# A change to a kernel

A Trainium2 kernel in raw Bass. Each change is traced through the code before it is run; then its result is given, and at the end why.

## The inputs

From the reference program:

~~~python
D_MODEL = 1024
BATCH = 1
SEQ = 1024
DEPTH = 1
DEC_BATCH = 8
DEC_SEQ = 16
PAST_LEN = 512
CHUNK = 64
HEAD_DIM = 64
N_HEADS = D_MODEL // HEAD_DIM
H_B = (5 * N_HEADS) // 16
H_C = (5 * N_HEADS) // 16
H_A = N_HEADS - H_B - H_C
D_MIX = N_HEADS * HEAD_DIM
D_IN = 3 * D_MIX + H_A
BAND_CHUNKS = 8
BAND = BAND_CHUNKS * CHUNK
REL_CLIP = 128
N_REL = 2 * REL_CLIP + 1
Q_BLOCK = 128
N_GROUPS = 4
EXPERTS_PER_GROUP = 4
N_EXPERTS = N_GROUPS * EXPERTS_PER_GROUP
TOP_K = 2
D_EXPERT = D_MODEL // 4
D_PLE = 256
FORGET_BIAS = 2.0
EPS = 1e-6
ATTN_SCALE = HEAD_DIM ** -0.5
NEG_INF = -1e30
kernel_name = 'streaming_hybrid_fox_band_stickbreak_hmoe'
~~~

The reference program's inputs, by name, type and shape:

~~~text
x_prompt: float32 [1, 1024, 1024]
x_sample: float32 [8, 16, 1024]
p_prompt: float32 [1, 1, 1024, 256]
p_sample: float32 [1, 8, 16, 256]
cache_a_k: float32 [1, 8, 512, 6, 64]
cache_a_v: float32 [1, 8, 512, 6, 64]
cache_a_logf: float32 [1, 8, 512, 6]
cache_b_k: float32 [1, 8, 512, 5, 64]
cache_b_v: float32 [1, 8, 512, 5, 64]
cache_c_k: float32 [1, 8, 512, 5, 64]
cache_c_v: float32 [1, 8, 512, 5, 64]
norm_mix: float32 [1, 1024]
w_in: float32 [1, 1024, 3078]
b_f: float32 [1, 6]
g_qa: float32 [1, 64]
g_ka: float32 [1, 64]
g_qb: float32 [1, 64]
g_kb: float32 [1, 64]
rel_bias: float32 [1, 5, 257]
g_mix_out: float32 [1, 1024]
w_out: float32 [1, 1024, 1024]
norm_ffn: float32 [1, 1024]
w_router_group: float32 [1, 1024, 4]
b_router_group: float32 [1, 4]
w_router_expert: float32 [1, 1024, 16]
b_router_expert: float32 [1, 16]
w_exp_gate: float32 [1, 16, 1024, 256]
w_exp_up: float32 [1, 16, 1024, 256]
w_exp_down: float32 [1, 16, 256, 1024]
w_ple: float32 [1, 256, 1024]
norm_ple: float32 [1, 1024]
w_ple_gate: float32 [1, 1024, 1024]
~~~

## The kernel

This version passes the check below. Parts that the changes do not touch are left out, as marked.

~~~python
from contextlib import ExitStack
import concourse.bass as bass
from concourse import mybir
F32 = mybir.dt.float32
F32R = mybir.dt.float32r
BF16 = mybir.dt.bfloat16
ACT = mybir.ActivationFunctionType
ALU = mybir.AluOpType
AX = mybir.AxisListType
ds = bass.ds
P = 128
D = 1024
KD = D // P
SEQ = 1024
NB, TS = 8, 16
PAST = 512
TOK = SEQ + NB * TS
NT = TOK // P
QT = SEQ // P
H, HD = 16, 64
HA, HB, HC = 6, 5, 5
# ... lines 22 to 24 left out
EXT = 768
PT = PAST // P
NE, NG, EG, DE = 16, 4, 4, 256
DP = 256
ROWS = 104
BS = 2 * ROWS
BLOCKS = (2 * TOK - NE) // BS + NE
PAIRS = (BLOCKS + 1) // 2
# ... lines 33 to 39 stand in the diff
SCALE = HD ** -0.5
def wait(e, sem, count, own=None):
# ... lines 42 to 44 left out
    if own is not None and not isinstance(count, int):
        e.sem_inc(own, 1)
class Steps:
    def __init__(self, e, sem, base, own=None):
        self.e, self.sem, self.base, self.n, self.own = e, sem, base, 0, own
    def then(self, ins):
        self.n += 1
        ins.then_inc(self.sem, 1)
        wait(self.e, self.sem, self.base + self.n, self.own)
# ... lines 54 to 83 left out
def fill_matrices(pool, c, s):
# ... lines 85 to 88 left out
        s.then(pool.affine_select(out=v, in_=v, compare_op=op, fill=fill, base=base,
                                  pattern=pattern, channel_multiplier=mult))
# ... lines 91 to 104 left out
    rows = c["block_rows"]
# ... lines 106 to 118 left out
def causal_scores(pe, c, score, qT, kT, q):
    two = range(2)
# ... lines 121 to 123 left out
    for lo in range(0, P * (q + 1), 512):
        hi = min(lo + 512, P * (q + 1))
        for e in two:
            rows = slice(HD * e, HD * e + HD)
# ... lines 128 to 130 left out
def projection(nc, c, a, dram, h, early):
    with ExitStack() as ctx:
        sb = lambda n, s, d=F32: ctx.enter_context(nc.sbuf_tensor(n, s, d))
        ps = lambda n, s: ctx.enter_context(nc.psum_tensor(n, s, F32))
        used = []
        def sem(n):
            used.append(ctx.enter_context(nc.semaphore(n)))
            return used[-1]
        two = range(2)
# ... lines 140 to 145 left out
        ZS, XS, QS = 4, 3, 4
# ... lines 147 to 153 left out
        late = h[:, 4:4 + XS, :].rearrange("p g n -> p (g n)")
        stage = [late[:, SEQ * u:SEQ * u + SEQ].rearrange("p (k n) -> p k n", k=KD) for u in range(XS)]
        biasx = late[0:HB, 0:EXT]
        cp = late[0:HA, 0:2 * SEQ].rearrange("h (i n) -> h i n", i=2)
# ... lines 158 to 177 left out
        tp = score[:, 0, :].rearrange("p (u n) -> p u n", u=2)
# ... lines 179 to 239 left out
        with nc.Block() as block:
# ... lines 241 to 409 left out
            def _(act):
# ... lines 411 to 420 left out
                def rows(n):
# ... lines 422 to 495 left out
            def _(dve):
# ... lines 497 to 515 left out
                def scale_heads(U):
# ... lines 517 to 527 left out
                    for i, (lo, hi) in enumerate(((0, na), (na, nh))):
                        if lo < hi:
                            part = row[:, HD * lo:HD * hi].rearrange("p (h d) -> p h d", d=HD)
                            ins = dve.tensor_tensor(part, part, gk[:, i, :].unsqueeze(1).to_broadcast([P, hi - lo, HD]), ALU.mult)
# ... lines 532 to 634 left out
    for half in range(2):
# ... lines 636 to 639 left out
def sample_values(pe, out, pt_new, pt_past, v, cv):
    both = v[:, QT, :].unsqueeze(1).to_broadcast([P, 2, HD])
    pe.matmul(out.rearrange("p (e d) -> p e d", d=HD), pt_new, both, start=True, stop=False, skip_group_check=True)
    for kt in range(PT):
        for j in range(NB // 2):
            rows = slice(2 * TS * j, 2 * TS * j + 2 * TS)
# ... lines 646 to 655 left out
def norm_heads(dve, row, sm, gmo, m2):
    for g, (h0, nh) in enumerate(GROUPS):
        cols = slice(HD * h0, HD * (h0 + nh))
        ins = dve.scalar_tensor_tensor(out=m2[:, cols], in0=row[:, cols], scalar=sm[:, g:g + 1], in1=gmo[:, cols],
                                       op0=ALU.mult, op1=ALU.mult)
    return ins
def heads(nc, c, a, dram, merged, released, early, late, mixw):
    name = "heads_"
    with ExitStack() as ctx:
        sb = lambda n, s, d=F32: ctx.enter_context(nc.sbuf_tensor(name + n, s, d))
        ps = lambda n, s: ctx.enter_context(nc.psum_tensor(name + n, s, F32))
        def sem(n):
            released.append(ctx.enter_context(nc.semaphore(name + n)))
            return released[-1]
        two = range(2)
# ... lines 671 to 683 left out
        spare = lambda i, n: early["ring"][:, NT * 2 * HD + P * i:NT * 2 * HD + P * (i + n)]
# ... lines 685 to 691 left out
        tp = ps("turn", [P, 2, 512])
# ... lines 693 to 698 left out
        for g, (h0, nh) in enumerate(pairs):
            if nh == 2:
                tiles = [(q, q) for q in ([0, 7, 3, 6, 2, 5, 1, 4] if band(g) else [7, 6, 5, 4, 0, 3, 1, 2] if forget(g) else [7, 0, 6, 1, 5, 2, 4, 3])]
            else:
                tiles = [(7, 0), (6, 1), (5, 2), (4, 3)]
# ... lines 704 to 758 left out
        with nc.Block() as block:
            @block.sync
            def _(sp):
                def load_tokens(g):
# ... lines 763 to 769 left out
                    else:
                        for t, src in ((qT, j), (kT, KD + j)):
                            for e in two:
                                rows = dram["qkT"][src, HD * (h0 % 2):HD * (h0 % 2) + HD, :]
# ... lines 774 to 776 left out
                    for e in range(nh):
                        if forget(g):
                            load_forget_bias(sp, dram, h0 + e, bias[u][:, e, :], bias_loaded[u])
                        elif band(g):
                            at = P * EXT * (h0 + e - HA)
                            rows = bass.AP(dram["bias"].tensor, at + P - 1, [[EXT - 1, P], [1, PAST + P]])
# ... lines 783 to 832 left out
            def _(pe):
                ident, identb = c["ident"], c["identb"]
                def scores(U):
# ... lines 836 to 846 left out
                    rows = lambda e: slice(HD * e, HD * e + HD)
# ... lines 848 to 852 left out
                    if not prompt(U):
# ... lines 854 to 859 left out
                        for e in parts(U):
                            for j in range(NB // 2):
                                some = slice(2 * TS * j, 2 * TS * j + 2 * TS)
# ... lines 863 to 869 left out
                    for i in two:
                        for e in parts(U):
                            some = keys(U, e)[4 * i:4 * i + 4]
# ... lines 873 to 894 left out
                def values(U):
# ... lines 896 to 903 left out
                    at = {b: x for x, b in enumerate(blocks[U])}
# ... lines 905 to 989 left out
            def _(dve):
# ... lines 991 to 1034 left out
                def write(U):
# ... lines 1036 to 1056 left out
                    rows = op[:, s, P:2 * P].rearrange("p (e d) -> p e d", d=HD)
# ... lines 1058 to 1064 left out
                    elif soft(U):
                        ins = dve.tensor_tensor(out(q[0]), rows, by.unsqueeze(2).to_broadcast([P, nh, HD]), ALU.mult)
# ... lines 1067 to 1069 left out
                for x in range(NU + 2):
# ... lines 1071 to 1089 left out
                    if x == NU - 2:
                        dve.wait_ge(mixw["gmo_loaded"], 16)
                        dve.wait_ge(mixw["m_scale"], 1)
                        norm_heads(dve, merged[:, 0, :], mixw["sm"][:, 0, :], mixw["gmo"], mixw["m2"]).then_inc(mixw["m_normed"], 1)
# ... lines 1094 to 1097 left out
def over_tile_steps(e, step):
# ... lines 1099 to 1102 left out
        step(2 * m + 1, 1, m)
    step(NT - 1, 0, NT // 2)
# ... lines 1105 to 1111 stand in the diff
        sem = lambda n: ctx.enter_context(nc.semaphore("mix_" + n))
        two = range(2)
        w_out, w_low, w_r, b_r, gmo, gff, gcol = (mixw[n] for n in ("w_out", "w_low", "w_r", "b_r", "gmo", "gff", "gcol"))
# ... lines 1115 to 1121 left out
        mT = [mixw["mT"]] + [pair_mT[n % 2][:, :, :] for n in range(1, NT)]
        mT_low = [mixw["mT_low"]] + [pair_low[n % 2][:, :, :] for n in range(1, NT)]
        hT = sb("hT", [P, KD, P])
# ... lines 1125 to 1131 stand in the diff
        x_loaded = [sem(f"x_loaded{u}") for u in two]
        act_chain, m_scale, m_normed, m_turned = (mixw[n] for n in ("act_chain", "m_scale", "m_normed", "m_turned"))
# ... lines 1134 to 1153 left out
        with nc.Block() as block:
            @block.sync
            def _(sp):
# ... lines 1157 to 1162 left out
                sp.dma_start(g_ple[:, :], a["norm_ple_cols"]).then_inc(gate_loaded, 16)
                for n in range(NT):
                    if n + 2 < NT:
                        load(n + 2)
# ... lines 1167 to 1172 stand in the diff
            def _(pe):
                def turn(src, dst, ready, copied, n, done):
# ... lines 1175 to 1231 left out
            def _(act):
                def scale_heads(n):
                    wait(act, m_normed, n - 1)
                    group_scale(act, c, merged[:, n, :], sq, sm[:, n % 2, :], act_chain, 6 * n)
                    act.sem_inc(m_scale, 1)
# ... lines 1237 to 1248 left out
                def copies(src, dst, turned, free, count, n, done):
                    for half in two:
                        act.wait_ge(turned, 2 * n + half + 1)
                        wait(act, free, count)
                        act.activation(dst[:, 4 * half:4 * half + 4, :].rearrange("p j n -> p (j n)"), src[:, half, :],
                                       ACT.Copy).then_inc(done, 1)
# ... lines 1255 to 1276 left out
            def _(dve):
                def norm_merged(n):
                    dve.wait_ge(m_scale, n + 1)
                    wait(dve, m_turned, 2 * n)
                    norm_heads(dve, merged[:, n, :], sm[:, n % 2, :], gmo, m2[n]).then_inc(m_normed, 1)
                def norm_rows(n):
                    dve.wait_ge(h_scale, n + 1)
                    wait(dve, x_stored[n % 2], 16 * (n // 2))
# ... lines 1285 to 1341 left out
            def _(pool):
# ... lines 1343 to 1347 left out
                pool.iota(counts_i["lane"][:, :], pattern=[[0, 1]], base=0, channel_multiplier=1).then_inc(iotas, 1)
# ... lines 1349 to 1358 left out
                pool.memset(zeros[:, :], 0.0).then_inc(zero_made, 1)
                pool.wait_ge(zero_made, 1)
                spread = zeros[:, :].unsqueeze(1).to_broadcast([ROWS, 4, D // 4])
                for j in range(4 * LEAST_PAIRS, 4 * PAIRS):
                    pool.dma_start(dram["grouped"][j * ROWS:(j + 1) * ROWS, :].rearrange("p (i n) -> p i n", i=4), spread)\
                        .then_inc(zeroed, 16)
# ... lines 1365 to 1371 stand in the diff
        sem = lambda n: ctx.enter_context(nc.semaphore("moe_" + n))
        two = range(2)
        U32 = mybir.dt.uint32
        LATE = NT - EARLY_PLE
        SB2 = 2 * SLOTBLOCKS
        FT = DE // P
# ... lines 1378 to 1383 stand in the diff
        spare = lambda lo, n: taken[:, lo:lo + n]
        t16, M1, M2 = (spare(NT * NE * i, NT * NE).rearrange("p (n g e) -> p n g e", n=NT, g=NG) for i in range(3))
        M, pos = (spare(NT * NE * i, NT * NE).rearrange("p (n e) -> p n e", n=NT) for i in (3, 4))
        cmp = spare(NT * NE * 5, NT * NE).rearrange("p (e n) -> p e n", e=NE)
        M12 = spare(NT * NE, 2 * NT * NE).rearrange("p (k n e) -> p k n e", k=2, n=NT)
# ... lines 1389 to 1391 left out
        before = sb("before", [P, NE + 1])
        first_two = sb("first_two", [P, 2, NE])
        owner_two = sb("owner_two", [P, 2])
        bown = sb("bown", [P, SLOTBLOCKS])
        half_ = sb("half", [P, 1])
        slotf, part = (sb(n, [P, 2, NT]) for n in ("slotf", "part"))
        part_i = sb("part_i", [P, 2, NT], mybir.dt.int32)
        part_b, row_b = (sb(n, [P, 2, NT], BF16) for n in ("part_b", "row_b"))
# ... lines 1400 to 1419 stand in the diff
        turned_x = sb("xT", [P, 2 * KD * BS])
        xT = [turned_x[:, KD * BS * u:KD * BS * u + KD * BS].rearrange("p (k n) -> p k n", k=KD) for u in two]
        half_words = lambda lo, n: turned_x[:, lo:lo + n // 2].bitcast(BF16)
        at_row = half_words(0, 2 * NT * ROWS).rearrange("p (k n r) -> p k n r", k=2, n=NT)
        at_part = half_words(NT * ROWS, 2 * NT * SB2).rearrange("p (k n b) -> p k n b", k=2, n=NT)
# ... lines 1425 to 1430 stand in the diff
        hid_high, hid_low = (sb(n, [P, FT * BS], F32R) for n in ("hid_high", "hid_low"))
# ... lines 1432 to 1438 stand in the diff
        hT_low = [hT_both[:, 2 * D + D * u:3 * D + D * u].rearrange("p (k n) -> p k n", k=KD) for u in two]
        wg_high = [sb(f"wg_high{i}", [P, KD, 512], F32R) for i in two]
        ssq = sb("ssq", [P, NT])
        rstd = sb("rstd", [P, NT])
# ... lines 1443 to 1449 stand in the diff
        chosen = sem("chosen")
        counted = sem("counted")
        owned = sem("owned")
        two_owned = sem("two_owned")
# ... lines 1454 to 1459 stand in the diff
        split_high = sem("split_high")
# ... lines 1461 to 1477 left out
        y_stored = sem("y_stored")
# ... lines 1479 to 1485 stand in the diff
        late_loaded = [sem(f"late_loaded{i}") for i in range(LATE)]
        pled_half = sem("pled_half")
        ple_copied = sem("ple_copied")
# ... lines 1489 to 1524 left out
        with nc.Block() as block:
            @block.sync
            def _(sp):
                def step(b, u, m, last):
                    if last != "past":
                        e = sp.value_load(owner[0:1, ds(b, 1)], min_val=0, max_val=NE - 1)
                        if isinstance(b, int) and b == 1:
                            sp.wait_ge(x_loaded, 32)
                            sp.wait_ge(late_pled, 2 * LATE)
# ... lines 1534 to 1536 left out
                        if isinstance(b, int) and b == 1:
                            for i in range(LATE):
                                sp.wait_ge(late_copied, 2 * i + 2)
                                sp.dma_start(dram["ple"][P * i:P * i + P, :], late_pq[i]).then_inc(late_stored, 16)
                    if last == "past":
                        wait(sp, upped, b - 1, own)
                        sp.dma_start(wp, a["w_ple"].rearrange("(k p) n -> p k n", p=P)).then_inc(wp_loaded, 16)
                        sp.dma_start(pT, a["pT"][0:EARLY_PLE].rearrange("i p k n -> p i k n")).then_inc(p_loaded, 16)
                    if not (isinstance(b, int) and b < 2):
                        wait(sp, y_taken, YC * (b - 1), own)
                        sp.dma_start(block_rows(b - 2), y).then_inc(y_stored, 16)
                    if last == "past":
# ... lines 1549 to 1567 stand in the diff
                    sp.dma_start(a["y"][(NT - 1) * P:NT * P, 512 * half:512 * half + 512],
                                 yo[:, (NT - 1) % 2, 512 * half:512 * half + 512]).then_inc(out_stored[(NT - 1) % 2], 16)
# ... lines 1570 to 1572 left out
            def _(pool):
                def gather(b, u):
                    second = isinstance(b, int) and b == 1
                    if isinstance(b, int) and b == 2:
                        pool.wait_ge(turned, TG)
# ... lines 1578 to 1584 stand in the diff
                        rows_of = lambda t: index[:, u, t:t + 1]
                    for t in two:
                        pool.indirect_dma_start(out=(xg_second if second else xg)[:, t, :], out_offset=None, in_=dram["x_rows"],
                                                in_offset=bass.IndirectOffsetOnAxis(ap=rows_of(t), axis=0))\
                            .then_inc(x_second_loaded if second else x_loaded, 16)
                def step(b, u, m, last):
# ... lines 1591 to 1596 left out
                    if isinstance(b, int) and b == 1:
                        pool.wait_ge(late_stored, 16 * LATE)
                    pool.dma_start(wd[u], a["w_ed"][ds(e, 1)].rearrange("a (f p) n -> p (a f) n", p=P))\
# ... lines 1600 to 1606 stand in the diff
                wait(pool, y_stored, 32 * pairs + 16, pool_turns)
                def gather_rows(n):
# ... lines 1609 to 1613 left out
                def scale(n):
# ... lines 1615 to 1617 left out
                    pool.tensor_tensor(rstd[:, n:n + 1], rstd[:, n:n + 1], counts["root"][:, :], ALU.pow).then_inc(scaled, 1)
# ... lines 1619 to 1625 left out
            def _(pe):
# ... lines 1627 to 1677 left out
                        up(u, 1, 0)
                        up(u, 1, 1).then_inc(upped, 1)
# ... lines 1680 to 1686 stand in the diff
                    pe.wait_ge(p_loaded, 16)
                    for half in halves:
                        if n == 0 and half == 1:
                            pe.wait_ge(y_taken, 2 * YC * pairs)
                        wait(pe, ple_copied, 2 * n + half - 1)
# ... lines 1692 to 1705 left out
                def gate(n, half):
# ... lines 1707 to 1710 left out
                    for k in range(KD):
                        for i, (xs, ws) in enumerate(((hT, wg), (hT_low, wg_high), (hT, wg_high))):
                            mm = pe.matmul(gu[:, u, half, :], xs[u][:, k, :], ws[half][:, k, :],
                                           start=(k == 0 and i == 0), stop=(k == KD - 1 and i == 2))
                    if half == 1:
# ... lines 1716 to 1743 stand in the diff
                pe.wait_ge(wp_loaded, 16)
                pe.wait_ge(y_taken, 2 * YC * pairs - 1)
                for n in range(EARLY_PLE - 1):
                    ple(n)
# ... lines 1748 to 1757 left out
            def _(act):
                def copies(b, u):
                    for g in range(TG):
                        act.wait_ge(turned, TG * b + g + 1)
                        wait(act, upped, b - 1)
                        act.activation(xT[u][:, 2 * g:2 * g + 2, :].rearrange("p j n -> p (j n)"), tp[:, g % 2, 0:2 * BS],
                                       ACT.Copy).then_inc(copied, 1)
                def step(b, u, m, last):
                    if behind(b):
# ... lines 1767 to 1769 left out
                        act.activation(sig[:, :], gu[:, uu, 0, 0:FT * BS], ACT.Sigmoid).then_inc(opened, 1)
# ... lines 1771 to 1773 left out
                        act.activation(last_high if last == "past" else hid_high[:, :], sig[:, :], ACT.Copy).then_inc(raised, 1)
                    if last is None:
                        copies(b + 1, 1 - u)
                    if last != "past":
                        act.wait_ge(down_loaded[u], 16 * (m + 1))
                        wait(act, downed, YC * (b - 1))
                        act.activation(wd_high[u], wd[u], ACT.Copy).then_inc(down_split, 1)
# ... lines 1781 to 1787 stand in the diff
                        wait(act, gated, n - 1)
                        act.activation(hT[n % 2][:, 4 * half:4 * half + 4, :].rearrange("p j n -> p (j n)"), tp[:, half, :],
                                       ACT.Copy).then_inc(h_copied, 1)
# ... lines 1791 to 1800 left out
                def open_last():
                    n = NT - 1
                    act.wait_ge(scaled, n + 1)
                    wait(act, finished, n - 1)
                    for half in two:
# ... lines 1806 to 1811 stand in the diff
                for i in two:
# ... lines 1813 to 1828 stand in the diff
                    copy_ple(n)
                copy_ple(EARLY_PLE - 1, (0,))
                copy_rows(0)
                copy_ple(EARLY_PLE - 1, (1,))
# ... lines 1833 to 1840 left out
            def _(dve):
# ... lines 1842 to 1848 left out
                def take(b, to):
                    if to is y:
                        wait(dve, y_stored, 16 * b)
                    for t in two:
                        for half in two:
                            dve.wait_ge(downed, YC * b + 2 * t + half + 1)
                            dve.tensor_copy(to[:, t, 512 * half:512 * half + 512], yp[0:ROWS, half, :]).then_inc(y_taken, 1)
                def step(b, u, m, last):
                    if not behind(b):
                        split()
                    else:
# ... lines 1860 to 1863 left out
                        dve.tensor_tensor(sig[:, :], sig[:, :], gu[:, uu, 1, 0:FT * BS], ALU.mult).then_inc(multiplied, 1)
# ... lines 1865 to 1873 left out
                    if last != "past":
                        dve.wait_ge(down_split, b + 1)
                        dve.tensor_tensor(wd_low[u], wd[u], wd_high[u].bitcast(F32), ALU.subtract).then_inc(down_lowered, 1)
                def add_first():
# ... lines 1878 to 1882 left out
                    for half, signal in ((0, half_added), (1, added)):
                        some = slice(512 * half, 512 * half + 512)
                        dve.scalar_tensor_tensor(out=h[:, 0, some], in0=rows[0][:, 1, some], scalar=gates[:, 1, 0:1],
                                                 in1=h[:, 0, some], op0=ALU.mult, op1=ALU.add).then_inc(signal, 1)
# ... lines 1887 to 1893 left out
                def lower(n):
                    for half in two:
# ... lines 1896 to 1899 left out
                        dve.tensor_tensor(lo, tp[:, half, :], hi.bitcast(F32), ALU.subtract).then_inc(h_lowered, 1)
                def finish(n):
                    u = n % 2
                    s = Steps(dve, finish_chain, n)
                    if n < EARLY_PLE:
                        dve.wait_ge(ple_copied, 2 * n + 2)
                    else:
# ... lines 1907 to 1913 stand in the diff
                    u = n % 2
                    s = Steps(dve, finish_chain, n)
                    dve.wait_ge(late_loaded[n - EARLY_PLE], 16)
                    wait(dve, out_stored[u], 16 * (n // 2))
# ... lines 1918 to 1924 stand in the diff
                bc = lambda x: x.unsqueeze(2).to_broadcast([P, NT, 4])
                G = logits[:, :, 0:NG]
                E4 = logits[:, :, NG:].rearrange("p n (g e) -> p n g e", e=EG)
                desc_b = counts["desc"][:, :].unsqueeze(1).to_broadcast([P, NT, 4])
# ... lines 1929 to 1935 left out
                kn = lambda x: x[:, :, :, :].rearrange("p k n b -> p (k n) b")
# ... lines 1937 to 1948 left out
                dve.sem_inc(chosen, 1)
                t(dve.tensor_tensor(ge[:, :, :], G, bc(mg[:, :]), ALU.subtract))
                t(dve.tensor_tensor(m1[:, :], m2[:, :], m1[:, :], ALU.subtract))
                dve.sem_inc(to_act, 1)
# ... lines 1953 to 1963 left out
                t(dve.tensor_tensor(both, both, pos[:, :, :].unsqueeze(1).to_broadcast([P, 2, NT, NE]), ALU.mult))
                t(dve.tensor_reduce(slotf[:, :, :], both, AX.X, ALU.add))
                t(dve.tensor_scalar(part[:, :, :], slotf[:, :, :], -0.5 * (ROWS - 1), 1.0 / ROWS, ALU.add, ALU.mult))
                t(dve.tensor_copy(part_i[:, :, :], part[:, :, :]))
# ... lines 1968 to 1988 stand in the diff
                t(dve.tensor_tensor(token_f[:, :], token_f[:, :], tab[0:ROWS, SB2:2 * SB2], ALU.add))
                t(dve.tensor_copy(table[:, :], token_f[:, :]))
                dve.sem_inc(table_ready, 1)
                t(dve.tensor_tensor(bcmp[:, :, :], counts["block"][:, 0:SLOTBLOCKS].unsqueeze(2).to_broadcast([P, SLOTBLOCKS, NE]),
# ... lines 1993 to 1998 left out
                dve.sem_inc(owned, 1)
# ... lines 2000 to 2016 left out
def program(nc, a, dram):
    with ExitStack() as ctx:
        sb = lambda n, s, d=F32: ctx.enter_context(nc.sbuf_tensor(n, s, d))
        sem = lambda n: ctx.enter_context(nc.semaphore(n))
# ... lines 2021 to 2024 left out
        logits = sb("logits", [P, NT, NG + NE])
        gates = sb("gates", [P, 2, NT])
        slots = sb("slots", [P, 2, NT], mybir.dt.uint32)
        owner = sb("owner", [1, SLOTBLOCKS + 1], mybir.dt.int32)
        merged = h
        counts = {n: sb(n + "_counts", [P, w]) for n, w in COUNTS + (("ones", NE), ("root", 1), ("fresh", NE * NT))}
        counts |= {n + "_b": sb(n + "_counts_b", [P, dict(COUNTS)[n]], BF16) for n in ("block", "row")}
        g_ple = sb("norm_ple_cols", [P, KD])
        with nc.sbuf_tensor("w_gate_raw", [P, 2, KD, 512], F32) as raw:
            wg_raw = [raw[:, i, :, :] for i in range(2)]
        wg = [sb(n, [P, KD, 512], F32R) for n in ("w_high", "w_low")]
        with ExitStack() as both:
            early = {"w_high": wg[0], "w_low": wg[1]}
            early |= {n: both.enter_context(nc.sbuf_tensor(n, [P, 4 * 512], F32)) for n in ("ring", "z")}
# ... lines 2039 to 2051 left out
            early["score"] = attention.enter_context(nc.psum_tensor("score", [P, 2, SEQ], F32))
            released = projection(nc, c, a, dram, h, early)
            sbb = lambda n, s, d=F32: both.enter_context(nc.sbuf_tensor(n, s, d))
            with nc.sbuf_tensor("past1", [P, KD * 512], F32) as past1, nc.sbuf_tensor("w_out1", [P, KD, 512], F32) as wide:
# ... lines 2056 to 2058 left out
            late = {"kT1": k1[:, :], "v1": v1[:, :].rearrange("p (n w) -> p n w", n=NT),
                    "ckT1": past1[:, 0:NB // 2 * PAST].rearrange("p (j n) -> p j n", j=NB // 2),
                    "cv1": past1[:, NB // 2 * PAST:KD * 512].rearrange("p (b t d) -> p b t d", b=NB, t=PT)}
            mixw = {"w_out": [past1[:, :].rearrange("p (k n) -> p k n", k=KD), wide[:, :, :]],
# ... lines 2063 to 2065 left out
            mixw |= {n: wg[0][:, 2 * i:2 * i + 2, :].rearrange("p a (b n) -> p (a b) n", n=P)
                     for n, i in (("mT", 1), ("mT_low", 2))}
            mixw["score"] = early["score"]
            mixw |= {n: sem(n) for n in ("gmo_loaded", "act_chain", "m_scale", "m_normed", "m_turned")}
# ... lines 2070 to 2078 stand in the diff
    from concourse.bass_utils import run_bass_kernel_spmd
    i = {k: np.asarray(v) for k, v in inputs.items()}
    x = np.concatenate([i["x_prompt"][0], i["x_sample"].reshape(NB * TS, D)])
    p = np.concatenate([i["p_prompt"][0, 0], i["p_sample"][0].reshape(NB * TS, DP)])
    kc = np.concatenate([i["cache_a_k"][0], i["cache_b_k"][0], i["cache_c_k"][0]], axis=2)
    vc = np.concatenate([i["cache_a_v"][0], i["cache_b_v"][0], i["cache_c_v"][0]], axis=2)
    cols = lambda v: v[0].reshape(-1, P).T
# ... lines 2086 to 2108 left out
    arrays, a, dram = {}, {}, {}
# ... lines 2110 to 2114 left out
    for name, shape in scratch.items():
        dram[name] = nc.dram_tensor("scratch_" + name, shape, F32, kind="Internal").ap()
# ... lines 2117 to 2119 left out
    def rows(t, lo, n, prompt, keep=0):
# ... lines 2121 to 2129 left out
~~~

## The check

Each version is built for the chip and then run in the instruction-level simulator with its race detector on. The run must end, and the outputs must be finite and agree with the reference within bounds. A version can fail by a data race, a semaphore race, a deadlock, NaN or inf, wrong values, a read of memory that it has not written, or a refusal by the build. The simulator fills memory that was never written with NaN and refuses most reads of bytes that still belong to an earlier tile.

## Change 1, to the kernel above

~~~diff
--- before.py
+++ after.py
@@ -33,7 +33,8 @@
 LEAST_PAIRS = ((2 * TOK + BS - 1) // BS + 1) // 2
 SLOTBLOCKS = 2 * PAIRS + 2
 COUNTS = (("desc", 4), ("step", NT), ("block", 2 * SLOTBLOCKS), ("row", ROWS), ("tile", NT), ("lane", 1))
-EARLY_PLE = 5
+EARLY_PLE = 4
+KEPT = 4
 OPEN = (7, 6, 5)
 EPS = 1e-6
 NEG = -1e30
@@ -1105,7 +1106,7 @@
     step(NT, 1, NT // 2)
 def among(x):
     return not isinstance(x, int) or 0 <= x < NT
-def mixing(nc, c, a, dram, merged, h, logits, released, mixw, x_stored, wg_raw, g_ple, counts, gate_loaded):
+def mixing(nc, c, a, dram, merged, h, logits, released, mixw, x_stored, wg_raw, g_ple, counts, gate_loaded, first_loaded):
     with ExitStack() as ctx:
         sb = lambda n, s, d=F32: ctx.enter_context(nc.sbuf_tensor("mix_" + n, s, d))
         ps = lambda n, s: ctx.enter_context(nc.psum_tensor("mix_" + n, s, F32))
@@ -1125,7 +1126,7 @@
         sq = mixw["spare"][:, 0:D]
         sm = mixw["sm"]
         sh = sb("sh", [P, 2])
-        zeros = mixw["spare"][0:ROWS, D:D + D // 4]
+        zeros = sb("zeros", [ROWS, D // 4])
         tm, tx = (mixw["score"][:, i, :].rearrange("p (u n) -> p u n", u=2) for i in two)
         om = ps("om", [P, 2, 512])
         lg = ps("lg", [P, 512])
@@ -1167,6 +1168,10 @@
                     if n in (2, 4):
                         i = n // 2 - 1
                         sp.dma_start(wg_raw[i], gv[:, :, 512 * i:512 * i + 512]).then_inc(gate_loaded, 16)
+                    if n == 5:
+                        sp.dma_start(mixw["wp"], a["w_ple"].rearrange("(k p) n -> p k n", p=P)).then_inc(first_loaded, 16)
+                        sp.dma_start(mixw["pT"], a["pT"][EARLY_PLE:EARLY_PLE + KEPT].rearrange("i p k n -> p i k n"))\
+                          .then_inc(first_loaded, 16)
                     sp.wait_ge(x_normed, n + 1)
                     sp.dma_start(dram["x_rows"][n * P:n * P + P, :], xn[:, n % 2, :]).then_inc(x_stored[n % 2], 16)
             @block.tensor
@@ -1365,7 +1370,7 @@
                 for s in released:
                     pool.sem_clear(s)
                 pool.wait_ge(zeroed, 16 * 4 * (PAIRS - LEAST_PAIRS))
-def moe(nc, c, a, dram, h, logits, gates, slots, owner, x_stored, wg_raw, wg, g_ple, counts, gate_loaded):
+def moe(nc, c, a, dram, h, logits, gates, slots, owner, x_stored, wg_raw, wg, g_ple, counts, gate_loaded, first_loaded, first_ple):
     with ExitStack() as ctx:
         sb = lambda n, s, d=F32: ctx.enter_context(nc.sbuf_tensor("moe_" + n, s, d))
         ps = lambda n, s: ctx.enter_context(nc.psum_tensor("moe_" + n, s, F32))
@@ -1378,6 +1383,7 @@
         KP = DP // P
         TG = KD // 2
         YC = 4
+        second_up = sb("second_up", [P, 4 * D])
         ge, gs, t4, gh, le, l2, oh1, oh2 = (sb(n, [P, NT, 4]) for n in ("ge", "gs", "t4", "gh", "le", "l2", "oh1", "oh2"))
         mg, m1, m2, pg, w1, den = (sb(n, [P, NT]) for n in ("mg", "m1", "m2", "pg", "w1", "den"))
         taken = sb("y", [P, 2 * D])
@@ -1400,20 +1406,23 @@
         token_f = sb("token_f", [ROWS, SB2])
         table = sb("table", [ROWS, SB2], U32)
         index = sb("index", [ROWS, 2, 2], U32)
+        first_f = sb("first_f", [ROWS, 4])
+        first_table = sb("first_table", [ROWS, 4], U32)
         lane, tiles = counts["lane"], counts["tile"]
-        with nc.sbuf_tensor("moe_room_low", [P, 14 * D], F32R) as low:
-            wd_low = [low[:, 8 * D + 2 * D * u:10 * D + 2 * D * u].rearrange("p (f n) -> p f n", f=FT) for u in two]
-        room = sb("room", [P, 14 * D])
+        with nc.sbuf_tensor("moe_room_low", [P, 10 * D], F32R) as low:
+            wd_low = [low[:, 4 * D + 2 * D * u:6 * D + 2 * D * u].rearrange("p (f n) -> p f n", f=FT) for u in two]
+        room = sb("room", [P, 10 * D])
         cols = lambda lo, n: room[:, lo:lo + n]
-        wgu = [cols(4 * D * u, 4 * D).rearrange("p (k f) -> p k f", k=KD) for u in two]
-        wd = [cols(8 * D + 2 * D * u, 2 * D).rearrange("p (f n) -> p f n", f=FT) for u in two]
-        xg, xg_second = (s[0:ROWS, :].rearrange("p (t n) -> p t n", t=2) for s in (cols(12 * D, 2 * D), taken[:, :]))
-        wp_first = cols(4 * D, 2 * D).rearrange("p (k n) -> p k n", k=KP)
-        pT_first = cols(6 * D, LATE * DP).rearrange("p (i k n) -> p i k n", i=LATE, k=KP)
+        wgu = [w.rearrange("p (k f) -> p k f", k=KD) for w in (cols(0, 4 * D), second_up[:, :])]
+        wd = [cols(4 * D + 2 * D * u, 2 * D).rearrange("p (f n) -> p f n", f=FT) for u in two]
+        xg, xg_second = (s[0:ROWS, :].rearrange("p (t n) -> p t n", t=2) for s in (cols(8 * D, 2 * D), taken[:, :]))
+        wp_first = first_ple["wp"]
+        pT_first = [first_ple["pT"][:, i, :, :] for i in range(KEPT)]
+        pT_first += [second_up[:, 2 * D + DP * i:2 * D + DP * i + DP].rearrange("p (k n) -> p k n", k=KP) for i in range(LATE - KEPT)]
         wp = cols(0, 2 * D).rearrange("p (k n) -> p k n", k=KP)
         pT = cols(2 * D, EARLY_PLE * DP).rearrange("p (i k n) -> p i k n", i=EARLY_PLE, k=KP)
-        pq = cols(4 * D, 6 * D).rearrange("p (n d) -> p n d", n=6)
-        rows = [cols(10 * D + 2 * D * u, 2 * D).rearrange("p (k n) -> p k n", k=2) for u in two]
+        pq = [second_up[:, D * i:D * i + D] for i in range(4)] + [cols(4 * D + D * i, D) for i in two]
+        rows = [cols(6 * D + 2 * D * u, 2 * D).rearrange("p (k n) -> p k n", k=2) for u in two]
         yo = taken[:, :].rearrange("p (u n) -> p u n", u=2)
         with nc.sbuf_tensor("moe_last_hid", [P, 2 * KD * BS], F32R) as last_hid:
             last_high, last_low = (last_hid[:, FT * BS * i:FT * BS * i + FT * BS] for i in two)
@@ -1425,6 +1434,9 @@
         token = half_words(NT * (ROWS + SB2), 4 * NT * SB2).rearrange("p (k n i b) -> p k n i b", k=2, n=NT, i=2)
         at = NT * (ROWS + 3 * SB2)
         bcmp = turned_x[:, at:at + SLOTBLOCKS * NE].rearrange("p (b e) -> p b e", b=SLOTBLOCKS)
+        at += SLOTBLOCKS * NE
+        at_first = half_words(at, 2 * NT * 4).rearrange("p (k n b) -> p k n b", k=2, n=NT)
+        token_first = half_words(at + NT * 4, 4 * NT * 4).rearrange("p (k n i b) -> p k n i b", k=2, n=NT, i=2)
         sq = turned_x[:, 0:D]
         gate_e = [turned_x[:, D + D * u:2 * D + D * u] for u in two]
         sig = sb("sig", [P, FT * BS])
@@ -1432,7 +1444,7 @@
         y = taken[0:ROWS, :].rearrange("p (t n) -> p t n", t=2)
         y_last = xg
         with nc.sbuf_tensor("moe_late_ple", [P, 4 * D], F32) as late_ple:
-            late_pq = [cols(10 * D + D * i, D) if i < 2 else late_ple[:, D * i:D * i + D] for i in range(LATE)]
+            late_pq = [cols(6 * D + D * i, D) if i < 2 else late_ple[:, D * (i - 2):D * (i - 1)] for i in range(LATE)]
         hT_both = sb("wd_high", [P, 4 * D], F32R)
         wd_high = [hT_both[:, 2 * D * u:2 * D * u + 2 * D].rearrange("p (f n) -> p f n", f=FT) for u in two]
         hT = [hT_both[:, D * u:D * u + D].rearrange("p (k n) -> p k n", k=KD) for u in two]
@@ -1443,7 +1455,7 @@
         tp = ps("tp", [P, 2, 512])
         gu = ps("gu", [P, 2, 2, 512])
         yp = ps("yp", [P, 2, 512])
-        rank, cp, tab = yp[:, 0, :], yp[:, 1, :], tp[:, 0, :]
+        rank, cp, tab, first_tab = yp[:, 0, :], yp[:, 1, :], tp[:, 0, :], tp[:, 1, :]
         chain = sem("route_chain")
         to_act = sem("to_act")
         from_act = sem("from_act")
@@ -1454,6 +1466,9 @@
         at_part_made = sem("at_part_made")
         at_row_made = sem("at_row_made")
         lanes_made = sem("lanes_made")
+        tiles_made = sem("tiles_made")
+        first_tabled = sem("first_tabled")
+        first_ready = sem("first_ready")
         tabled = sem("tabled")
         indexed = sem("indexed")
         table_ready = sem("table_ready")
@@ -1479,7 +1494,7 @@
         dve_chain = sem("dve_chain")
         wp_loaded = sem("wp_loaded")
         p_loaded = sem("p_loaded")
-        first_loaded = sem("first_loaded")
+        last_loaded = sem("last_loaded")
         late_pled = sem("late_pled")
         late_copied = sem("late_copied")
         late_stored = sem("late_stored")
@@ -1549,19 +1564,20 @@
                         for t in two:
                             wait(sp, y_taken, YC * b - 2 + 2 * t, own)
                             sp.dma_start(block_rows(b - 1)[:, t, :], y_last[:, t, :]).then_inc(y_stored, 16)
-                sp.dma_start(wp_first, a["w_ple"].rearrange("(k p) n -> p k n", p=P)).then_inc(first_loaded, 16)
-                sp.dma_start(pT_first, a["pT"][EARLY_PLE:NT].rearrange("i p k n -> p i k n")).then_inc(first_loaded, 16)
+                for i in range(KEPT, LATE):
+                    sp.dma_start(pT_first[i], a["pT"][EARLY_PLE + i]).then_inc(last_loaded, 16)
                 sp.wait_ge(two_owned, 1)
                 over_blocks(sp, step, begun=True)
                 def load_late(n):
-                    sp.dma_start(pq[:, n % 6, :], dram["ple"][P * (n - EARLY_PLE):P * (n - EARLY_PLE) + P, :])\
+                    sp.dma_start(pq[n % 6], dram["ple"][P * (n - EARLY_PLE):P * (n - EARLY_PLE) + P, :])\
                       .then_inc(late_loaded[n - EARLY_PLE], 16)
                 for n in range(NT - 1):
                     sp.wait_ge(finished, n + 1)
                     sp.dma_start(a["y"][n * P:n * P + P, :], yo[:, n % 2, :]).then_inc(out_stored[n % 2], 16)
                     if n == 0:
-                        load_late(EARLY_PLE)
-                    if EARLY_PLE < n + 6 < NT:
+                        for i in range(EARLY_PLE, 6):
+                            load_late(i)
+                    if n + 6 < NT:
                         load_late(n + 6)
                 for half in two:
                     sp.wait_ge(finished, NT + half)
@@ -1578,7 +1594,10 @@
                     elif not second:
                         wait(pool, turned, TG * b, pool_turns)
                     if isinstance(b, int):
-                        rows_of = lambda t: table[:, 2 * b + t:2 * b + t + 1]
+                        if b == 2:
+                            pool.wait_ge(table_ready, 1)
+                        source = first_table if b < 2 else table
+                        rows_of = lambda t: source[:, 2 * b + t:2 * b + t + 1]
                     else:
                         pool.tensor_copy(index[:, u, :], table[:, ds(2 * b, 2)]).then_inc(indexed, 1)
                         wait(pool, indexed, b - 2, pool_turns)
@@ -1600,7 +1619,7 @@
                         .then_inc(down_loaded[u], 16)
                 for u in two:
                     pool.wait_ge(x_stored[u], 16 * ((NT + 1 - u) // 2))
-                pool.wait_ge(table_ready, 1)
+                pool.wait_ge(first_ready, 1)
                 gather(0, 0)
                 gather(1, 1)
                 pairs = over_blocks(pool, step)
@@ -1680,7 +1699,7 @@
                 def late(i, half):
                     wait(pe, late_copied, 2 * i + half - 3)
                     for k in range(KP):
-                        mm = pe.matmul(gu[:, i % 2, half, :], pT_first[:, i, k, :], wp_first[:, k, 512 * half:512 * half + 512],
+                        mm = pe.matmul(gu[:, i % 2, half, :], pT_first[i][:, k, :], wp_first[:, k, 512 * half:512 * half + 512],
                                        start=(k == 0), stop=(k == KP - 1))
                     mm.then_inc(late_pled, 1)
                 def ple(n, halves=two):
@@ -1716,28 +1735,40 @@
                         mm.then_inc(gated, 1)
                     elif n == NT - 1:
                         mm.then_inc(last_half, 1)
+                pe.wait_ge(first_loaded, 32)
+                for i in two:
+                    late(i, 0)
+                    late(i, 1)
                 pe.wait_ge(chosen, 1)
                 ranks = rank[:, 0:NT * NE].rearrange("p (n e) -> p n e", e=NE)
                 pe.matmul(cp[:, 0:NE], c["ones"][:, :], S[:, NT - 1, :], start=True, stop=True)
                 pe.matmul(ranks, c["keep_stick"][:, :], M[:, :, :], start=True, stop=False, skip_group_check=True)
                 pe.matmul(ranks[:, 1:NT, :], c["ones"][:, :], S[:, 0:NT - 1, :], start=False, stop=True, skip_group_check=True)\
                   .then_inc(counted, 1)
-                pe.wait_ge(first_loaded, 32)
-                late(0, 0)
-                late(0, 1)
-                late(1, 0)
+                late(2, 0)
+                late(2, 1)
+                for k in two:
+                    pe.wait_ge(at_row_made, k + 1)
+                    for n in range(NT):
+                        mm = pe.matmul(first_tab[0:ROWS, 0:8], at_row[:, k, n, :],
+                                       token_first[:, k, n, :, :].rearrange("p a b -> p (a b)"),
+                                       start=(k == 0 and n == 0), stop=(k == 1 and n == NT - 1))
+                mm.then_inc(first_tabled, 1)
+                late(3, 0)
+                late(3, 1)
+                pe.wait_ge(tiles_made, 1)
                 pe.wait_ge(lanes_made, 1)
                 for k in two:
-                    pe.wait_ge(at_row_made, k + 1)
                     for n in range(NT):
                         mm = pe.matmul(tab[0:ROWS, 0:2 * SB2], at_row[:, k, n, :],
                                        token[:, k, n, :, :].rearrange("p a b -> p (a b)"),
                                        start=(k == 0 and n == 0), stop=(k == 1 and n == NT - 1))
                 mm.then_inc(tabled, 1)
-                late(1, 1)
-                for i in range(2, LATE):
+                pe.wait_ge(last_loaded, 16 * (LATE - KEPT))
+                for i in range(KEPT, LATE):
                     late(i, 0)
                     late(i, 1)
+                pe.wait_ge(first_ready, 1)
                 pe.wait_ge(table_ready, 1)
                 turn(0, 0, 0, range(TG))
                 pairs = over_blocks(pe, step)
@@ -1781,7 +1812,7 @@
                 def copy_ple(n, halves=two):
                     for half in halves:
                         act.wait_ge(pled_half, 2 * n + half + 1)
-                        act.activation(pq[:, n % 6, 512 * half:512 * half + 512], yp[:, half, :], ACT.Copy).then_inc(ple_copied, 1)
+                        act.activation(pq[n % 6][:, 512 * half:512 * half + 512], yp[:, half, :], ACT.Copy).then_inc(ple_copied, 1)
                 def copy_rows(n):
                     for half in two:
                         act.wait_ge(h_turned, 2 * n + half + 1)
@@ -1806,6 +1837,11 @@
                         act.wait_ge(gated if half else last_half, n + 1 if half else 1)
                         act.activation(gate_e[n % 2][:, 512 * half:512 * half + 512], gu[:, n % 2, half, :], ACT.Sigmoid,
                                        scale=rstd[:, n:n + 1]).then_inc(gate_opened, 1)
+                def copy_late(i, half):
+                    act.wait_ge(late_pled, 2 * i + half + 1)
+                    act.activation(late_pq[i][:, 512 * half:512 * half + 512], gu[:, i % 2, half, :], ACT.Copy).then_inc(late_copied, 1)
+                copy_late(0, 0)
+                copy_late(0, 1)
                 act.wait_ge(gate_loaded, 16 * 3)
                 for u in two:
                     act.wait_ge(x_stored[u], 16 * ((NT + 1 - u) // 2))
@@ -1813,16 +1849,17 @@
                     for k in range(KD):
                         act.activation(wg_high[i][:, k, :], wg_raw[i][:, k, :], ACT.Copy, scale=g_ple[:, k:k + 1])\
                            .then_inc(split_high, 1)
+                        if k in (2, 5):
+                            copy_late(i + 1, k // 3)
                 act.wait_ge(to_act, 1)
                 act.activation(gs[:, :, :], ge[:, :, :], ACT.Exp)
                 act.activation(w1[:, :], m1[:, :], ACT.Exp).then_inc(from_act, 1)
                 act.wait_ge(at_part_made, 1)
                 act.activation(token[:, :, :, 1, :].rearrange("p k n b -> p (k n) b"),
                                at_part[:, :, :, :].rearrange("p k n b -> p (k n) b"), ACT.Copy, scale=lane[:, :]).then_inc(lanes_made, 1)
-                for i in range(LATE):
-                    for half in two:
-                        act.wait_ge(late_pled, 2 * i + half + 1)
-                        act.activation(late_pq[i][:, 512 * half:512 * half + 512], gu[:, i % 2, half, :], ACT.Copy).then_inc(late_copied, 1)
+                for i in range(3, LATE):
+                    copy_late(i, 0)
+                    copy_late(i, 1)
                 copies(0, 0)
                 over_blocks(act, step)
                 for n in range(EARLY_PLE - 1):
@@ -1907,7 +1944,7 @@
                         dve.wait_ge(late_loaded[n - EARLY_PLE], 16)
                     dve.wait_ge(gate_opened, n + 1)
                     wait(dve, out_stored[u], 16 * (n // 2))
-                    s.then(dve.tensor_tensor(yo[:, u, :], pq[:, n % 6, :], gate_e[u], ALU.mult))
+                    s.then(dve.tensor_tensor(yo[:, u, :], pq[n % 6], gate_e[u], ALU.mult))
                     dve.tensor_tensor(yo[:, u, :], yo[:, u, :], h[:, n, :], ALU.add).then_inc(finished, 1)
                 def finish_last():
                     n = NT - 1
@@ -1918,7 +1955,7 @@
                     for half in two:
                         some = slice(512 * half, 512 * half + 512)
                         dve.wait_ge(gate_opened, n + half + 1)
-                        s.then(dve.tensor_tensor(yo[:, u, some], pq[:, n % 6, some], gate_e[u][:, some], ALU.mult))
+                        s.then(dve.tensor_tensor(yo[:, u, some], pq[n % 6][:, some], gate_e[u][:, some], ALU.mult))
                         dve.tensor_tensor(yo[:, u, some], yo[:, u, some], h[:, n, some], ALU.add).then_inc(finished, 1)
                 s = Steps(dve, chain, 0)
                 t = s.then
@@ -1968,21 +2005,32 @@
                 t(dve.tensor_copy(part_b[:, :, :], part_i[:, :, :]))
                 t(dve.scalar_tensor_tensor(out=row_b[:, :, :], in0=part_b[:, :, :], scalar=-float(ROWS), in1=slotf[:, :, :],
                                            op0=ALU.mult, op1=ALU.add))
-                t(dve.tensor_tensor(kn(at_part), counts["block_b"][:, :].unsqueeze(1).to_broadcast([P, 2 * NT, SB2]),
-                                    part_b[:, :, :].rearrange("p k n -> p (k n)").unsqueeze(2).to_broadcast([P, 2 * NT, SB2]),
-                                    ALU.is_equal))
-                dve.sem_inc(at_part_made, 1)
+                parts_of = lambda w: (counts["block_b"][:, 0:w].unsqueeze(1).to_broadcast([P, 2 * NT, w]),
+                                      part_b[:, :, :].rearrange("p k n -> p (k n)").unsqueeze(2).to_broadcast([P, 2 * NT, w]),
+                                      ALU.is_equal)
+                tiles_of = lambda w: tiles[:, :].unsqueeze(1).unsqueeze(3).to_broadcast([P, 2, NT, w])
+                t(dve.tensor_tensor(kn(at_first), *parts_of(4)))
+                t(dve.tensor_tensor(token_first[:, :, :, 0, :], at_first[:, :, :, :], tiles_of(4), ALU.mult))
+                t(dve.tensor_scalar(token_first[:, :, :, 1, :].rearrange("p k n b -> p (k n) b"), kn(at_first), lane[:, :], None,
+                                    ALU.mult))
+                for k in two:
+                    t(dve.tensor_tensor(at_row[:, k, :, :], counts["row_b"][:, :].unsqueeze(1).to_broadcast([P, NT, ROWS]),
+                                        row_b[:, k, :].unsqueeze(2).to_broadcast([P, NT, ROWS]), ALU.is_equal))
+                    dve.sem_inc(at_row_made, 1)
                 t(dve.tensor_tensor(first_two[:, :, :], counts["block"][:, 0:2].unsqueeze(2).to_broadcast([P, 2, NE]),
                                     cum.unsqueeze(1).to_broadcast([P, 2, NE]), ALU.is_ge))
                 t(dve.tensor_reduce(owner_two[:, :], first_two[:, :, :], AX.X, ALU.add))
                 t(dve.tensor_copy(owner[:, 0:2], owner_two[0:1, :]))
                 dve.sem_inc(two_owned, 1)
-                t(dve.tensor_tensor(token[:, :, :, 0, :], at_part[:, :, :, :],
-                                    tiles[:, :].unsqueeze(1).unsqueeze(3).to_broadcast([P, 2, NT, SB2]), ALU.mult))
-                for k in two:
-                    t(dve.tensor_tensor(at_row[:, k, :, :], counts["row_b"][:, :].unsqueeze(1).to_broadcast([P, NT, ROWS]),
-                                        row_b[:, k, :].unsqueeze(2).to_broadcast([P, NT, ROWS]), ALU.is_equal))
-                    dve.sem_inc(at_row_made, 1)
+                dve.wait_ge(first_tabled, 1)
+                t(dve.tensor_scalar(first_f[:, :], first_tab[0:ROWS, 0:4], float(P), None, ALU.mult))
+                t(dve.tensor_tensor(first_f[:, :], first_f[:, :], first_tab[0:ROWS, 4:8], ALU.add))
+                t(dve.tensor_copy(first_table[:, :], first_f[:, :]))
+                dve.sem_inc(first_ready, 1)
+                t(dve.tensor_tensor(kn(at_part), *parts_of(SB2)))
+                dve.sem_inc(at_part_made, 1)
+                t(dve.tensor_tensor(token[:, :, :, 0, :], at_part[:, :, :, :], tiles_of(SB2), ALU.mult))
+                dve.sem_inc(tiles_made, 1)
                 t(dve.tensor_copy(slots[:, :, :], slotf[:, :, :]))
                 dve.wait_ge(tabled, 1)
                 t(dve.tensor_scalar(token_f[:, :], tab[0:ROWS, 0:SB2], float(P), None, ALU.mult))
@@ -2070,9 +2118,13 @@
             heads(nc, c, a, dram, merged, released, early, late, mixw)
             x_stored = [sem(f"x_rows_stored{u}") for u in range(2)]
             gate_loaded = sem("gate_loaded")
-            mixing(nc, c, a, dram, merged, h, logits, released, mixw, x_stored, wg_raw, g_ple, counts, gate_loaded)
+            first_loaded = sem("first_ple_loaded")
+            mixw["wp"] = early["ring"][:, :].rearrange("p (k n) -> p k n", n=D)
+            mixw["pT"] = early["z"][:, D:D + KEPT * DP].rearrange("p (i k n) -> p i k n", i=KEPT, n=P)
+            mixing(nc, c, a, dram, merged, h, logits, released, mixw, x_stored, wg_raw, g_ple, counts, gate_loaded, first_loaded)
             attention.close()
-        moe(nc, c, a, dram, h, logits, gates, slots, owner, x_stored, wg_raw, [w[:, :, :] for w in wg], g_ple, counts, gate_loaded)
+        moe(nc, c, a, dram, h, logits, gates, slots, owner, x_stored, wg_raw, [w[:, :, :] for w in wg], g_ple, counts, gate_loaded,
+            first_loaded, mixw)
 def kernel(**inputs):
     import numpy as np
     import concourse.bacc as bacc
~~~

### Trace

1. The diff, in order.
- `EARLY_PLE` goes from 5 to 4 and `KEPT = 4` is new. With NT = 9, `LATE = NT - EARLY_PLE` goes from 4 to 5.
- mixing: `zeros` becomes its own tensor. At `n == 5` the sync queue loads `mixw["wp"]` and `mixw["pT"]` (`first_loaded`, 32).
- moe: `second_up` [P, 4D] is new and `room` shrinks from 14D to 10D. `wgu`, `wd`, `xg`, `wp_first`, `pT_first`, `pq`, `rows` and `wd_low` are re-placed.
- `first_f`, `first_table`, `at_first`, `token_first` and `first_tab` (bank `tp[:, 1, :]`) are new.
- `late_pq` is re-placed for five tiles.
- Semaphores `tiles_made`, `first_tabled`, `first_ready` and `last_loaded` are new.
- sync: only pT tile 8 is loaded here, and `load_late` for tiles 4 and 5 comes after tile 0.
- pool: blocks 0 and 1 gather through `first_table`, block 2 waits `table_ready`.
- PE, ACT and DVE: the late products and the routing table are interleaved anew.
- program: `wp` is placed in `ring`, `pT` in `z[:, D:2D]`.

2. Early loads. `ring` and `z` are 2048 floats each, so `wp` takes 2·1024 and `pT` takes 4·256 = 1024 at z columns 1024..2047, exactly to the end. `sq` is `spare[:, 0:D]`, and `zeros` has left `spare[:, D:...]`. Does anything else in mixing live in `ring`? The definitions of `spare`, `gmo` and the others are left out, so this stays unsettled and carries no finding.

3. Do the bytes survive into moe? `ring` and `z` belong to `both`, which closes before `moe(...)`. `second_up` is the first tensor moe makes and has 4D words, the size of ring plus z. So `wp_first` = `second_up` 0..2D, pT = 3D..4D, and tile 8 goes to 2D..2D+256. They do not overlap. Overwriting by `wgu[1]` is held by `sp.wait_ge(late_pled, 2 * LATE)` at b == 1, now 10. That closes it.

4. Scratch inside `turned_x`. BLOCKS = 2288//208 + 16 = 27, PAIRS = 14, SLOTBLOCKS = 30, SB2 = 60. `at` = 9·(104+180) = 2556, plus 30·16 = 3036. `at_first` takes 72 bf16 = 36 words and `token_first` 144 bf16 = 72 words, ending at 3144. `turned_x` has 2·8·208 = 3328 words, so it fits.

5. Deadlock around the late tiles. PE does late 0 and 1 before `chosen`: waits on `late_copied` are −3, −2, −1, 0, all passing. late(2,0) and late(2,1) need 1 and 2, ACT's two copies of tile 0, which wait only for PE's late(0,·), issued before. ACT's `copy_late(2, …)` at k = 2 and 5 of i = 1 needs `chosen`, which DVE signals before `to_act`. late(3,·) needs 3 and 4, and ACT reaches 6 before its `to_act` wait. `at_part_made` comes after DVE's `first_tabled`, which PE raises after late 2. Then `lanes_made` follows, then late(4,·) needing 5 and 6. No cycle appears.

6. PSUM. `first_tab` is bank tp 1 and `tab` is tp 0. PE writes `tab` after its wait for `tiles_made`, which DVE raises after its reads of `first_tab`, and the banks differ. `turn(0, ...)` on both tp banks follows `first_ready` and `table_ready`, each raised after a chained `t(...)`. The gu banks of `late` alternate by `i % 2` and half, with the reuse count four copies back: late(2,0) needs copy 1, which is tile 0 half 0. Correct.

7. `first_table` has 4 columns, and blocks 0 and 1 use `2*b + t` = 0..3. Block 2 waits `table_ready`. Good.

8. Where do the five `late_pq` tiles lie? i = 0, 1: `cols(6 * D + D * i, D)`, which is `wd[1]` (6D..8D). i = 2, 3, 4: `late_ple[:, D * (i - 2):D * (i - 1)]`, columns 0..D, D..2D, 2D..3D. `moe_late_ple` is freed and `hT_both = sb("wd_high", [P, 4 * D], F32R)` takes its place at the same size. `wd_high[u]` is 2D·u..2D·u+2D. So tiles 2 and 3 lie in `wd_high[0]` and tile 4 in `wd_high[1]`. With the old formula (i = 2, 3 at 2D..4D) both lay in `wd_high[1]`, so `wd_high[0]` is newly occupied.

9. Who reads these tiles? The sync queue at b == 1: after `x_loaded` 32 and `late_pled` 10, for each i it waits `late_copied` 2i+2 and issues `sp.dma_start(dram["ple"][...], late_pq[i]).then_inc(late_stored, 16)`. The DMA reads SBUF until its completion.

10. Who writes over them? ACT in step b = 0, u = 0: `act.wait_ge(down_loaded[u], 16 * (m + 1))` = 16, `wait(act, downed, -4)`, which holds nothing, then `act.activation(wd_high[u], wd[u], ACT.Copy)`. Is a `late_stored` wait upstream? The printed one is on pool: `if isinstance(b, int) and b == 1: pool.wait_ge(late_stored, 16 * LATE)`, before `wd[1]` is loaded. That guards `wd[1]`, and through `down_loaded[1]` also `wd_high[1]`. The load of `wd[0]` at b = 0 goes earlier in pool's order.

11. Could another chain close it? Before this write ACT also runs `copies(1, 1)`, waiting for PE to turn block 1. That block comes from gather(1, 1), made after `first_ready` and the `x_stored` waits, not after `late_stored`. ACT's own copies of the late tiles come before its write, but they order the writes only, not the DMA's reads. PE's step lines are partly left out; no wait for `late_stored` is printed there. The Trainium skill's DMA page says the completion semaphore is the ordering a kernel author has, so issue on the sync queue proves nothing to ACT. The stores of tiles 2 and 3 and the block 0 write to `wd_high[0]` are unordered.

12. Tail. `pq[0..3]` in `second_up`, `pq[4..5]` at 4D..6D and `rows` at 6D..10D are disjoint. `wp` and `pT` take 3D of `cols(0, 4D)`. `load_late` runs 4, 5, 6 at n = 0, then 7 and 8; slots 0, 1, 2 are reused only after `finished` 1, 2, 3. That is sound.

13. Weighing: routing, tables and PSUM reuse hold up. The one fault found is that `late_pq[2]` and `late_pq[3]` share bytes with `wd_high[0]`, whose first writer on ACT waits for no store. In time the stores may well win, so values could stay right, but a race detector should report an unordered DMA read against an ACT write. The forecast is a data race in SBUF.

Verdict before the run: it fails with a data race (chance of passing: 12 in 100).

### Result

The version read memory that it had not written, or went out of bounds.

~~~text
RuntimeError: Attempt to read data for sbuf tensor moe_late_ple (id: 137) accessed memory that's potentially conflicting with
  - moe_wd_high (line 1375, 
~~~

## Trying a fix

Steps 8 to 11 already found this: `moe_late_ple` in the message is the home of `late_pq[2]` and `late_pq[3]`, whose stores read bytes that ACT's first write to `wd_high[0]` gives to `moe_wd_high`. The printed message is cut after line 1375.

~~~diff
--- before.py
+++ after.py
@@ -1807,4 +1807,6 @@
                         copies(b + 1, 1 - u)
                     if last != "past":
+                        if isinstance(b, int) and b == 0:
+                            act.wait_ge(late_stored, 16 * LATE)
                         act.wait_ge(down_loaded[u], 16 * (m + 1))
                         wait(act, downed, YC * (b - 1))
~~~

ACT now waits for all five stores, a count of 80, before its first write to `wd_high[0]`. The sync queue issues them at block 1, after `x_loaded`, `late_pled` and `late_copied`, which need nothing that ACT does later. A deadlock is possible only through left-out lines of `over_blocks` or the sync step. A second fault may also lie behind this one, likely in the `ring` placement that step 2 left open. Chance of passing: 80 in 100.

The patched version passed the check.

The run confirms that waiting for `late_stored` at 80 before the block 0 copy cures the fault and brings no deadlock under the check; the patched version was not run on a chip. It gives up the overlap of that copy with the five stores, though only those of tiles 2 and 3 read `wd_high[0]`. Moving pool's `late_stored` wait before the load of `wd[0]` is another place, not run.

## Why change 1 failed

Before the change, i = 2 and 3 lay under `wd_high[1]`, behind pool's `late_stored` wait before the b == 1 load of `wd[1]`. The refusal is the checker's rule. A chip could be harmed too (not run): by the DMA page of the Trainium skill only a completion semaphore orders the access, so weights could be stored as PLE rows.

The trace in hindsight. Steps 8 to 11 reached the right bytes, writer and reader. The error is in step 13, "a race detector should report an unordered DMA read against an ACT write", together with "the stores may well win". It assumed, without tracing, that the order would be kind and that the race detector would speak first.

The check also refuses a read of bytes that belong to another tile, and here one space goes by two names. Steps 10 and 11 had listed what ACT waits for, but step 13 did not weigh the order that this allows: the copy in ACT's step for block 0 can run before sync, in its step for block 1, has stored tiles 2 and 3 as third and fourth. That pointed to the refused read that the result reports.

Step 2 left the placement in `ring` and `z` open. The patched version keeps those placements and passes, so they held no fault that the check could find.

To carry over. When a change adds a tile to a buffer whose space a later tensor reuses, find for each slice the new owner's first write and check that it is ordered, by its own wait or through a chain of others, after every access to the old slice, a DMA's read included. If it is not, and the two go by different tensor names, weigh the refused stale read against the race report.
